# A change to a kernel

A Trainium2 kernel in raw Bass. Each change is traced through the code before it is run; then its result is given, and at the end why.

## The inputs

From the reference program:

~~~python
D_MODEL = 1024
BATCH = 1
SEQ = 512
DEPTH = 1
CHUNK = 64
N_META = 16
EPS = 1e-6
POOL_WIDTH = 512
POOL_GROUPS = 4
POOL_GROUP_DIM = POOL_WIDTH // POOL_GROUPS
POOL_WINDOWS = (2, 4, 8, 16)
GLA_HEADS = 4
GLA_DK = 64
GLA_DV = 128
GLA_KEY = GLA_HEADS * GLA_DK
GLA_VAL = GLA_HEADS * GLA_DV
GLA_GATE_RANK = 16
GLA_TAU = 16.0
D_FF = 4 * D_MODEL
IN_SIZES = (POOL_WIDTH, GLA_KEY, GLA_KEY, GLA_VAL, GLA_VAL, GLA_GATE_RANK, D_MODEL, D_MODEL)
N_IN = sum(IN_SIZES)
IN_SPLITS = [int(s) for s in np.cumsum(IN_SIZES)[:-1]]
MEM_LEN = 256
D_MIX = D_MODEL
D_RWKV = D_MIX // 2
D_CONV = D_MIX - D_RWKV
RWKV_HEAD = 64
RWKV_HEADS = D_RWKV // RWKV_HEAD
CONV_WIDTH = 31
DECAY_LORA = 64
AAA_LORA = 64
MV_LORA = 32
GATE_LORA = 128
XA_HEADS = 4
XA_HEAD_DIM = D_MODEL // XA_HEADS
D_FF_2 = -(-8 * D_MODEL // (3 * 256)) * 256
RMS_EPS = 1e-6
LN_EPS = 1e-5
GN_EPS = 64e-5
DECAY_SCALE = math.exp(-0.5)
N_RWKV_COLS = 3 * D_RWKV + DECAY_LORA + AAA_LORA + GATE_LORA
def setup_inputs(seed=0):
    out = dict(first_inputs(seed))
    for name, value in second_inputs(seed + 1).items():
        if name != "x":
            out[name + "_2"] = value
    return out
def setup_inputs(seed=0):
    import zlib
    import numpy as np
    out = dict(_drawn_inputs(seed))
    spreads = {}
    factors = {'b_gate': 3.307, 'gla_norm': 2.672, 'conv_ln_b_2': 4.667, 'k_k_2': 5.777, 'lnx_b_2': 5.768}
    for name, (base, spread) in spreads.items():
        noise = np.random.default_rng([zlib.crc32(name.encode()), seed]).standard_normal(out[name].shape)
        drawn = base * np.exp(spread * noise) if base else spread * noise
        out[name] = __import__('jax').numpy.asarray(drawn.astype(out[name].dtype))
    for name, factor in factors.items():
        out[name] = (out[name] * factor).astype(out[name].dtype)
    return out
~~~

## The kernel

This version passes the check below. Parts that the changes do not touch are left out, as marked.

~~~python
import concourse.bass as bass
from concourse import mybir
from contextlib import ExitStack
import math
P = 128
UNIT = 2048
DECAY = math.exp(-0.5)
CSH = 26
LAST = {1: 30, 2: 30, 3: 30 - CSH}
PFIRST = 3
TURNS_2 = """
aaaallaaasasxaxxXaXaaxXxXsxxxXnnnnXsXXlnsyyyyYnnYnyYnnnnnnYYnnnnsnnyyyYlYnlYnnnnnnsnnlnnsnnnnwtnltttwt
ttlltttwwtltttttwwttwwttttttttttlttttttltltttvttttlvvvllbbbbSbSzlzzzbZZbbbZZlbbbzzzNzNSlZNZZZNNNlSrr
rRRNrrrNRRRNNrrNNNRSNNNNNRRNNNNNSNNlNNNNllSNNSNNNNlN
# ... lines 15 to 24 stand in the diff
        ("conv_ln_g_2", 4), ("conv_ln_b_2", 4), ("w0_2", 4), ("a0_2", 4), ("k_k_2", 4), ("k_a_2", 4),
# ... lines 26 to 48 left out
def unit_list():
    u = []
    def t(tag, w, r0, nk, cols, width=128, kind="T"):
        u.append((tag, w, r0, nk, tuple(cols), width, kind))
    def pair(tag, w, c0, n, nk=8, r0=0):
        for i in range(n):
            t(tag, w, r0, nk, (c0 + 256 * i, c0 + 256 * i + 128))
    t("a", "w_in", 0, 8, (0, 128), 128, "K")
    t("a", "w_in", 0, 8, (256, 384))
    pair("k", "w_in", 768, 1)
# ... lines 59 to 65 stand in the diff
    pair("ga", "w_in", 2064, 4)
    pair("gb", "w_in", 3088, 4)
# ... lines 68 to 73 left out
    for i in range(7):
        t("p", "w_in_first_2", 0, 8, [1024 + 128 * P_ORDER[2 * i + j] for j in range(2)])
        if i == PFIRST - 1:
            for c in range(4):
# ... lines 78 to 83 stand in the diff
    pair("wq", "wq_2", 0, 4)
    pair("xo", "wo_2", 0, 4)
    for g in range(3):
# ... lines 87 to 89 left out
        pair("dn", "w_down_2", 0, 4, nt, 1024 * g)
    return u
# ... lines 92 to 98 stand in the diff
        self.new, self.sems, self.total, self.value = new, {}, {}, {}
    def up(self, sem, key, by=1):
        self.total[sem] = self.total.get(sem, 0) + by
        self.value[key] = (sem, self.total[sem])
        return self.handle(sem), by
# ... lines 104 to 115 left out
class Eng:
    def __init__(self, raw, letter, book, value):
        self.raw, self.letter, self.book, self.value, self.seen = raw, letter, book, value, {}
    def wait_ge(self, *keys):
        for key in keys:
            if key is None or self.value is None:
                continue
            sem, n = self.value[key]
            if n > self.seen.get(sem, 0):
                self.seen[sem] = n
                self.raw.wait_ge(self.book.handle(sem), n)
    def up(self, *key):
        stage = key[1] if key[0] == "mm" else key[0]
        return self.book.up(self.letter + "_" + stage.split(".")[0], key)
    def landed(self, sem, *key):
        return self.book.up("d_" + sem, key, 16)
    def mm(self, out_, l, x, start=True, stop=True):
# ... lines 133 to 135 left out
    def act(self, out_, in_, fn, scale=1.0, bias=0.0):
        return self.raw.activation(out_, in_, fn, bias=bias, scale=scale)
    def cp(self, out_, in_, scale=1.0):
        return self.raw.activation(out_, in_, mybir.ActivationFunctionType.Copy, scale=scale)
    def tt(self, out_, a, b, o):
        return self.raw.tensor_tensor(out_, a, b, o)
# ... lines 142 to 145 left out
    def stt(self, out_, a, s, b, o1, o2):
        return self.raw.scalar_tensor_tensor(out=out_, in0=a, scalar=s, in1=b, op0=o1, op1=o2)
    def dma(self, dst, src):
        return self.raw.dma_start(dst, src)
class Plan:
    def __init__(self):
        self.steps, self.bank, self.before = [], {}, {}
# ... lines 153 to 155 left out
        self.bgs, self.pace, self.rate, self.weight = [], {}, 1, {}
        self.unit, self.loaded, self.cut = 0, set(), set()
        self.turns, self.names, self.acts, self.seen = None, {}, 0, 0
        self.base = {}
        for n, u in enumerate(UNITS):
            self.base.setdefault(u[0], []).append(n)
    def put(self, *step):
        self.acts += 1
        self.steps.append(step)
    def take(self, pool, *key):
        b = self.pools[pool].pop(0)
        self.bank[key], self.before[key] = b, self.user.get(b)
        self.user[b] = key
    def rel(self, pool, *key):
        self.pools[pool].append(self.bank[key])
# ... lines 171 to 174 left out
    def mark(self, *key):
        self.acts += 1
        self.done.add(key)
    def has(self, *keys):
        return all(k in self.done for k in keys)
# ... lines 180 to 209 left out
    def drain(self, *gs):
        while any(g in self.bgs for g in gs) if gs else self.bgs:
            self.step(1)
    def begin(self, *gs):
        self.bgs += gs
    def load(self, n):
        if n < len(UNITS) and n not in self.loaded:
            self.loaded.add(n)
            self.put("load", n)
    def split(self, n):
        if n < len(UNITS) and n not in self.cut:
            self.cut.add(n)
            self.put("split", n)
    def next_unit(self, tag, ahead=True):
        n = self.unit
        self.unit += 1
        assert UNITS[n][0] == tag, (UNITS[n], tag)
        self.load(n)
        self.load(n + 1)
        self.split(n)
        if ahead:
            self.split(n + 1)
            self.load(n + 2)
        return n
    def tile(self, n, j, i, meta=False):
        tag = UNITS[n][0]
        what = "mw" if meta else "mm"
        if meta:
            self.take("D", "t." + tag + "_m", i)
        self.take("D", "t." + tag, i)
        self.put(what, n, j, i, 0)
        self.step(mid=True)
        self.put(what, n, j, i, 1)
        self.put("ev." + tag, i)
        if meta:
            self.rel("D", "t." + tag + "_m", i)
        self.rel("D", "t." + tag, i)
        self.step()
    def rows(self, n, i, name):
# ... lines 249 to 254 left out
    def pair(self, n, i0):
        tag = UNITS[n][0]
        for j in range(2):
            self.take("D", "t." + tag, i0 + j)
        for k in range(UNITS[n][3]):
            self.put("ko", n, i0, k)
# ... lines 261 to 266 left out
    def cols(self, name, pool="D"):
# ... lines 268 to 270 left out
    def spread(self, name, pool="D"):
        self.take(pool, name + ".s")
        self.put("spread", name)
        self.rel(pool, name + ".s")
def schedule():
    pl = Plan()
    put, mark, has = pl.put, pl.mark, pl.has
# ... lines 278 to 389 left out
        K = ("t.a" if h else "t.a_m", 2 + j)
# ... lines 391 to 412 left out
    bgp, bgm = bg_pool(), bg_mem()
    pl.begin(bgp, bgm)
    pl.pace[bgm] = 2
# ... lines 416 to 424 left out
        pl.tile(n, j, j, meta=True)
# ... lines 426 to 428 left out
    pl.drain(bgm)
    pl.two_bank_sets()
    pl.begin(bg_gla())
    for uu in range(2):
        n = pl.next_unit("v")
        pl.rows(n, 4, "m")
        for i in range(4):
# ... lines 436 to 459 stand in the diff
                pl.tile(n, j, 2 * uu + j)
        mark(tag)
    pl.drain()
    pl.one_bank_set()
    for uu in range(2):
# ... lines 465 to 473 left out
    for uu in range(1, 4):
        n = pl.next_unit("wo")
        for j in range(2):
            pl.tile(n, j, 2 * uu + j)
    put("gfg")
    def early():
# ... lines 480 to 492 stand in the diff
    ahead_ = early()
    for g in range(4):
        for uu in range(4):
            n = pl.next_unit("f1")
            i0 = 8 * g + 2 * uu
# ... lines 498 to 515 left out
        for uu in range(4):
# ... lines 517 to 560 left out
    def bg_conv():
# ... lines 562 to 580 left out
        for i in range(4):
            put("conv.sq", i)
# ... lines 583 to 589 stand in the diff
        for i in range(5):
            if i < 4:
                put("conv.scale", i)
# ... lines 593 to 732 left out
    def bg_mem2():
# ... lines 734 to 743 left out
        for uu in range(4):
# ... lines 745 to 748 left out
            for mt in range(2):
                pl.take("D", "t.vm", n, mt)
                for k in range(0, 8, 2):
                    put("rows", n, mt, "mem", k, k + 2)
                    if k == 6:
                        put("ev.vm", n, mt)
# ... lines 755 to 762 stand in the diff
            yield
        for uu in range(2):
            n = pl.next_unit("wa")
# ... lines 766 to 783 left out
    pl.follow(TURNS, c=bg_conv(), g=bg_conv_pool(), p=bg_prep(), h=bg_head(0), i=bg_head(1), f=bg_fin(), o=bg_out(), m=bg_mem2())
    due = 3
    for uu in range(2, 7):
# ... lines 787 to 819 left out
    def passes(tag, stat, tiles, nk, weave):
        i0 = 4 if tag != "dn" else 20
        for q in range(4):
            pl.take("D", "t." + tag, i0 + q)
        def part(q, h, k0=0, k1=nk):
            put("mh", *tiles[q], i0 + q, h, k0, k1)
# ... lines 826 to 842 left out
    def ahead(what, name, h, *ks):
# ... lines 844 to 854 left out
                    put("mh", *tiles[q], 4 + q, h, k, k + nk // (1 + h))
# ... lines 856 to 967 left out
    pl.follow(TURNS_2, a=bg_pass("wb", [(n, q) for q in range(4)], 4), s=bg_stat("o2.rs", "x3.rs"),
              x=bg_sum("o2", "o2.rs", 0), X=bg_operand("o2", 0), y=bg_sum("o2", "o2.rs", 1), Y=bg_operand("o2", 1),
              n=bg_next("wq", wq0), l=bg_weights(wq0, gu0 + 4), w=bg_tiles("wq", wq0 + 2, xo0, 4), t=bg_att(),
              v=bg_tiles("xo", xo0 + 1, xo0 + 2, 2), b=bg_pass("xo", [(xo0 + 2 + q // 2, q % 2) for q in range(4)], 8),
              S=bg_stat("xo.rs", "x4.rs"), z=bg_sum("xo", "xo.rs", 0), Z=bg_operand("xo", 0),
              r=bg_sum("xo", "xo.rs", 1), R=bg_operand("xo", 1), N=bg_next("gu", gu0))
    pl.turns_to_end()
    pl.unit = gu0 + 2
# ... lines 976 to 983 left out
        for uu in range(4 if g < 2 else 2):
# ... lines 985 to 998 left out
def program(nc, wstream, vecs, cf, cu, xT, metaT, memT, pmix, gup, wlr, wau, gupg, out, x2s, kvs):
    f32, f32r, u8 = mybir.dt.float32, mybir.dt.float32r, mybir.dt.uint8
    ALU, ACT = mybir.AluOpType, mybir.ActivationFunctionType
    MUL, ADD, SUB, MAX, MIN, POW = ALU.mult, ALU.add, ALU.subtract, ALU.max, ALU.min, ALU.pow
    pl = schedule()
    ctx = ExitStack()
    with ctx:
        def sb(name, shape, dt=f32):
            return ctx.enter_context(nc.sbuf_tensor(name, shape, dt))
        raw = [sb(f"raw{i}", [P, UNIT]) for i in range(2)]
        WH = [sb(f"wh{i}", [P, UNIT], f32r) for i in range(2)]
        WL = [sb(f"wl{i}", [P, UNIT], f32r) for i in range(2)]
# ... lines 1011 to 1021 stand in the diff
        cuts = [0, 8, 24, 34, 47, 55, 75]
# ... lines 1023 to 1046 left out
        def F(s, n=512):
            return ZF[:, place(s):place(s) + n]
        def R(s, n=512):
            return ZR[:, place(s):place(s) + n]
# ... lines 1051 to 1054 left out
        def vec(name, i=0):
            c = vcol(name) + i
            return V[:, c:c + 1]
# ... lines 1058 to 1077 left out
        def ps(*key):
            return banks[pl.bank[key]]
        def half(x, h):
            return x[:, 256 * h:256 * h + 256]
        def freed(*key):
            k = pl.before[key]
            if k and k[0] in ("fin.y1", "fin.yc"):
                return k[0:2]
            if k and k[0] in DIRECT:
                return DIRECT[k[0]]
            if k and k[0] == "xr.t":
                return ("xr.s", k[1][0:2], 7, 1)
            return k
# ... lines 1091 to 1093 left out
        RS528 = U[:, RS0:RS0 + 528]
# ... lines 1095 to 1101 stand in the diff
        xv = xT.rearrange("(k p) t -> p k t", p=P)
# ... lines 1103 to 1105 left out
        los = nc.dram_tensor("lo_scratch", (len(PIECES) * P, 1024), f32, kind="Internal").ap()
# ... lines 1107 to 1113 stand in the diff
        def a_ap(i):
# ... lines 1115 to 1126 left out
        Dm = [F(55), F(56)]
# ... lines 1128 to 1134 stand in the diff
        km_ap = [F(47 + i // 2)[:, (i % 2) * 256:(i % 2) * 256 + 256] for i in range(8)]
        vm_ap = [[F([51, 58, 59, 60][c])[:, mt * 256:mt * 256 + 256] for c in range(4)] for mt in range(2)]
        AC = [F(48 + i) for i in range(8)]
        def gate_parts(i, h):
            n0, n1 = ((16, 528), (0, 16))[h]
            if h:
                return n0, n1, sm[:, 32 * i:32 * i + 16], sm[:, 32 * i + 16:32 * i + 32]
# ... lines 1142 to 1150 stand in the diff
        def mem2_src(k):
# ... lines 1152 to 1154 left out
        def o_hl(i):
            return R(32 + i), R(40 + i if i < 7 else 63)
        def xr_hl(name, i):
# ... lines 1158 to 1164 stand in the diff
        def head_bufs(hp, hh):
# ... lines 1166 to 1178 left out
        sg, at, TC, TD, kkv, kp, Pp, nB = F(38), F(39), F(65), F(66), F(67), F(69), F(0), F(1)
# ... lines 1180 to 1228 left out
        def operand(tag, i, k, h=1):
            if tag in ("a", "k", "q", "v", "r", "ga", "gb"):
                xh, xl = xw(k)
                return xh[:, 16:528], xl[:, 16:528], ("in.x", k)
            if tag == "po":
                return R(34 + k), R(39 + k), ("in.mx", k)
            if tag == "go":
                return R(62 + k), R(29 + k), ("in.os", k)
            if tag == "wo":
                return R(8 + k), R(16 + k), ("in.m", k)
            if tag == "f1":
                return R(24 + k), R(32 + k), ("ffn.u", k)
            if tag == "f2":
                return R(40 + k), R(48 + k), ("ffn.h", i // 8 * 8 + k)
            if tag in ("cv", "p"):
                return R(8 + k), R(16 + k), ("mid.x", k)
            if tag == "wa":
# ... lines 1246 to 1254 stand in the diff
            if tag == "xo":
                return (*o_hl(k), ("att.o", k // 2, k % 2))
            if tag == "gu":
                return (*xr_hl("xo", k), ("xr.x", "xo", k, h))
            return R(32 + k), R(40 + k), ("swi.h", i // 8 * 8 + k)
# ... lines 1260 to 1268 left out
        def both(step):
            def pair(hp, *more):
                for hh in range(2):
                    step(hp, hh, *more)
# ... lines 1273 to 1277 left out
        def tensor(e):
            def dense(n, j, b, k, x, N, done=None, c0=0):
                _, _, _, nk, _, w, _ = UNITS[n]
                b = b[0:w, c0:c0 + N]
                c = (j * nk + k) * w
                lh, ll = WH[n % 2][:, c:c + w], WL[n % 2][:, c:c + w]
                xh, xl, key = x
                e.wait_ge(("w.hi", n, min(c // 1024, len(cut_list(n)) - 1)) if n in EARLY else None,
                          ("w.lo", n, min(c // 1024, len(cut_list(n)) - 1)), key)
                e.mm(b, lh, xh, start=(k == 0), stop=False)
                e.mm(b, lh, xl, start=False, stop=False)
                t = e.mm(b, ll, xh, start=False, stop=(k == nk - 1))
                if done and k == nk - 1:
                    t.then_inc(*e.up("mm", *done))
            def mm(n, j, i, half):
                tag, nk = UNITS[n][0], UNITS[n][3]
                K = ("t." + tag, i)
# ... lines 1295 to 1301 stand in the diff
                if k == 0 and h == 0:
                    e.wait_ge(freed(*K))
                if k == 0 and h == 1 and tag not in ("wq", "gu"):
# ... lines 1305 to 1307 left out
            def mh(n, j, i, h, k0, k1):
                for k in range(k0, k1):
                    part(n, j, i, k, h)
            def koh(n, i0, k, h):
# ... lines 1312 to 1319 left out
            def lr():
# ... lines 1321 to 1341 left out
            def mw(n, j, i, h):
                for k in range(8):
                    wide(n, j, i, k, h)
            def kw(n, i0, k):
# ... lines 1346 to 1361 left out
            def kt(n, j, i, k):
# ... lines 1363 to 1366 left out
            def ko(n, i0, k):
                tag = UNITS[n][0]
                for j in range(2):
# ... lines 1370 to 1376 stand in the diff
                K = ("t." + UNITS[n][0], n, i)
                b = ps(*K)
                if k0 == 0:
                    e.wait_ge(freed(*K))
                for k in range(k0, k1):
# ... lines 1382 to 1384 left out
                    e.wait_ge(("w.hi", n, k // 4) if n in EARLY else None, ("w.lo", n, k // 4), key)
# ... lines 1386 to 1390 left out
            def cols(s):
# ... lines 1392 to 1401 left out
            def spread(s):
                n = STAT[s][3]
                b, o = ps(s + ".s"), tn_of(s)
                e.wait_ge(freed(s + ".s"), (s + ".rt",))
                for i in range(nt_of(s)):
                    t = e.mm(b[:, i * 128:i * 128 + n], o[:, i:i + 1].to_broadcast([n, 128]), ident[0:n, 0:n])
                t.then_inc(*e.up("mm", s + ".s"))
            def idle(m):
                e.wait_ge(freed("idle"))
                for i in range(m):
                    e.mm(ps("idle")[:, 0:256], WH[0][:, 0:128], half(R(32), 0))
            def gla_gate(i, h):
# ... lines 1414 to 1484 left out
            def mix(g):
                e.wait_ge(freed("in.mx", g), ("in.pool", g), ("in.pm",))
                e.mm(ps("in.mx", g)[:, :], pmx[:, g * 128:(g + 1) * 128], F(43 + g)).then_inc(*e.up("mm", "in.mx", g))
# ... lines 1488 to 1496 left out
                e.mm(ps("prep.w", hp)[:, :], wau_sb[0:64, hs], F(36)[0:64, :]).then_inc(*e.up("mm", "prep.w", hp))
                e.wait_ge(freed("prep.a", hp))
                e.mm(ps("prep.a", hp)[:, :], wau_sb[64:128, hs], F(36)[64:128, :]).then_inc(*e.up("mm", "prep.a", hp))
# ... lines 1500 to 1516 left out
                halves(ps("prep.n", hp), TC, blk2).then_inc(*e.up("mm", "prep.n", hp))
            def prep_kn(hp):
                e.wait_ge(freed("prep.kn", hp), ("prep.pw", hp))
                per_head(ps("prep.kn", hp), tn[:, 36:44]).then_inc(*e.up("mm", "prep.kn", hp))
# ... lines 1521 to 1524 left out
                turn(ps("prep.vt", hp), F(VS[hp])).then_inc(*e.up("mm", "prep.vt", hp))
            def prep_turn(hp, c):
                e.wait_ge(freed("prep.t", hp, c), ("prep." + ("nB", "K", "P")[c], hp))
                turn(ps("prep.t", hp, c), (nB, F(KS[hp]), Pp)[c]).then_inc(*e.up("mm", "prep.t", hp, c))
# ... lines 1529 to 1658 left out
            def fin_y(hp):
# ... lines 1660 to 1669 left out
            def fin_var(hp):
                e.wait_ge(freed("fin.var", hp), ("fin.sq", hp))
                halves(ps("fin.var", hp), ND, blk2).then_inc(*e.up("mm", "fin.var", hp))
            def fin_rs(hp):
                e.wait_ge(freed("fin.rs", hp), ("fin.pw", hp))
                per_head(ps("fin.rs", hp), tn[:, 44:52]).then_inc(*e.up("mm", "fin.rs", hp))
            def fin_g(hp):
# ... lines 1677 to 1692 left out
            def att_out(g, d):
                b = ps("att.o", g, d)
                e.wait_ge(freed("att.o", g, d), ("att.t", g, 1), ("kv.v",))
                for mt in range(2):
                    t = e.mm(b[:, :], vm_ap[mt][g][:, d * 128:(d + 1) * 128], F(28 + 2 * (g % 2) + mt),
# ... lines 1698 to 1704 stand in the diff
                "prep.turn": prep_turn, "head.a": head_a, "head.pk": head_pk, "head.rt": head_rt, "head.qt": head_qt,
                "head.aa": head_aa, "head.tz": head_tz, "head.x": head_x, "head.z": head_z, "head.px": both(head_px),
                "head.gh": both(head_gh), "fin.y1": fin_y1, "fin.m": fin_m, "fin.n": fin_n, "fin.s": fin_s, "fin.yc": fin_yc, "fin.y": fin_y,
# ... lines 1708 to 1710 left out
        def scalar(e):
# ... lines 1712 to 1721 left out
            def split(n):
                for c, (a, b) in enumerate(cut_list(n)):
                    e.wait_ge(("w.in", n), used(n - 2))
                    e.cp(WH[n % 2][:, a:b], raw[n % 2][:, a:b]).then_inc(*e.up("w.hi", n, c))
# ... lines 1726 to 1740 left out
            def spread(s):
                acc, _, _, n, _, _, _, dst = STAT[s]
                if s + ".s" in DIRECT:
                    return
                e.wait_ge(("mm", s + ".s"), *BEFORE_SPREAD.get(s, []))
                e.cp(dst, ps(s + ".s")[:, 0:(nt_of(s) - 1) * 128 + n]).then_inc(*e.up(s + ".s"))
            def gla_gate(i, h):
# ... lines 1748 to 1790 left out
            def gla_out(i):
                for h in (2 * i, 2 * i + 1):
                    e.wait_ge(("mm", "gla.o", h), ("mm", "gla.kt", 1))
# ... lines 1794 to 1799 left out
            def mix(g):
                e.wait_ge(("mm", "in.mx", g), ("in.pool", 3))
# ... lines 1802 to 1809 stand in the diff
                e.act(F(39 + i), F(34 + i), ACT.Sigmoid).then_inc(*e.up("in.rsg", i))
            def ev_ga(i):
                T = (TMP, TMP2)[i % 2]
                e.wait_ge(("t.ga", i))
                e.act(T, T, ACT.Sigmoid).then_inc(*e.up("in.gs", i))
            def ev_gb(i):
                e.wait_ge(("t.gb", i))
                e.act(F(i), F(i), ACT.Sigmoid).then_inc(*e.up("in.gb", i))
            def og(h):
                e.wait_ge(("in.og", h), ("mm", "gla.o", 3))
                e.cp(R(62 + h), F(OS[h])).then_inc(*e.up("in.oh", h))
# ... lines 1821 to 1881 left out
            def prep_gates(hp):
# ... lines 1883 to 1885 left out
                e.act(at, ps("prep.a", hp)[:, :], ACT.Tanh, bias=hv[:, 4 + hp:5 + hp],
                      scale=0.5).then_inc(*e.up("prep.a", hp))
# ... lines 1888 to 1935 left out
            def fin_mu(hp):
                e.wait_ge(("mm", "fin.mu", hp))
                e.act(ND, ps("fin.mu", hp)[:, :], ACT.Square).then_inc(*e.up("fin.sq", hp))
                e.cp(M2, ps("fin.mu", hp)[:, :]).then_inc(*e.up("fin.mu", hp))
            def fin_g(hp):
                e.wait_ge(("fin.g", hp))
# ... lines 1942 to 1948 stand in the diff
            def ev_wb(i):
                e.wait_ge(("t.wb", i))
                for h in range(2):
                    squares(f"o2.rs{h}", i, half(YS[i], h))
            def evh_wb(i, h):
                e.wait_ge(("t.wb" if h else "t.wb.0", i))
# ... lines 1955 to 1961 stand in the diff
                                                 (("t.p", 13),), (("p.w", 12),), (("p.w", 13),)][k // 2])
                e.cp(mem2_hl(k)[0], mem2_src(k), scale=vec("mem_norm_g_2", k)).then_inc(*e.up("mem.h2", k))
            def xr_a(name, k, h):
                tag, _, new, _, g = XR[name]
                e.wait_ge(("xr.s", name, k, h), ("mm", tag + ".0", 7))
                e.cp(half(xr_hl(name, k)[0], h), half(F(k), h),
                     scale=vec("norm_gains_2", g + k)).then_inc(*e.up("xr.h", name, k, h))
                squares(f"{new}{h}", k, half(F(k), h))
            def att_score(h, tt):
                c = 16 * (h % 2) + 4 * tt
                e.wait_ge(("att.mx", h, tt), ("mm", "t.wb", 7))
# ... lines 1973 to 2025 left out
        def vector(e):
            def lo(key, dst, src, hi, *of):
                e.wait_ge(of)
                e.tt(dst, src, rb(hi), SUB).then_inc(*e.up(*key))
            def lo_scaled(key, dst, src, s, hi, *of):
                e.wait_ge(of)
                e.stt(dst, src, s, rb(hi), MUL, SUB).then_inc(*e.up(*key))
# ... lines 2033 to 2035 left out
            def split(n):
                if n in EARLY:
                    return
                for c, (a, b) in enumerate(cut_list(n)):
                    lo(("w.lo", n, c), WL[n % 2][:, a:b], raw[n % 2][:, a:b], WH[n % 2][:, a:b], "w.hi", n, c)
# ... lines 2041 to 2069 left out
            def cols(s):
# ... lines 2071 to 2089 left out
            def ev_v(n, i):
                uu = n - pl.base["v"][0]
# ... lines 2092 to 2111 left out
            def gla_gate(i, h):
# ... lines 2113 to 2171 left out
            def mix(g):
# ... lines 2173 to 2238 left out
            def x2(i):
                e.wait_ge(("mid.a.s",), ("mid.a.sq", i), ("mid.b.sq", i), ("mid.xh", i), ("mid.x", i))
                e.stt(F(i), F(i), vec("norm_final", i), RA, MUL, MUL).then_inc(*e.up("mid.x2", i))
            def tap_v(i, tap):
# ... lines 2243 to 2251 left out
                else:
                    e.wait_ge(("conv.v", i, tap - 1), ("mm", "t.p", 13) if i > 1 else None)
                    e.stt(CO[i], src, w_, acc, MUL, ADD).then_inc(*e.up("conv.acc", i))
            def conv_join():
                e.wait_ge(("conv.acc", 3), ("conv.g", 3, 30))
                e.tt(CO[3], CO[3], CP, ADD).then_inc(*e.up("conv.j"))
            def conv_mean():
                e.wait_ge(("mm", "conv.mean"))
                for i in range(3):
                    e.tt(CO[i], CO[i], ps("conv.mean")[:, :], SUB).then_inc(*e.up("conv.mt", i))
                e.tt(CO[3], CO[3], ps("conv.mean")[:, :], SUB).then_inc(*e.up("conv.mean"))
            def conv_scale(i):
# ... lines 2264 to 2271 stand in the diff
                e.ts(hv[:, 4:8], V[:, a0:a0 + 4], 0.5, MUL)
# ... lines 2273 to 2279 left out
            def p_mix(i):
                f, x = P_ORDER[i], F(PSLOT[P_ORDER[i]])
                e.wait_ge(("p.s", i))
                e.stt(x[:, 1:512], ZB[i % 2][:, 0:511], vec("mu_first_2", f), x[:, 1:512], MUL, ADD).then_inc(*e.up("p.w", i))
# ... lines 2284 to 2378 left out
            def fin_y(hp):
# ... lines 2380 to 2382 left out
            def fin_var(hp):
                e.wait_ge(("mm", "fin.var", hp))
                e.ts(tn[:, 44:52], ps("fin.var", hp)[:, 0:8], 1.0 / 64, MUL, s2=64e-5, o2=ADD).then_inc(*e.up("fin.var", hp))
            def fin_rs(hp):
                e.wait_ge(("mm", "fin.rs", hp), ("fin.mu", hp))
                e.stt(M2, M2, vec("lnx_g_2", hp), ps("fin.rs", hp)[:, :], MUL, MUL).then_inc(*e.up("fin.rs", hp))
            def fin_g(hp):
                e.wait_ge(("fin.rs", hp), ("prep.bo", hp))
                e.stt(M2, M2, vec("lnx_b_2", hp), F(VS[hp]), ADD, ADD).then_inc(*e.up("fin.t5", hp))
                e.wait_ge(("mm", "fin.g", hp), ("fin.t5", hp))
# ... lines 2393 to 2399 stand in the diff
            def evh_wb(i, h):
# ... lines 2401 to 2418 stand in the diff
                e.ts(vm_out[mt], ps("t.vm", n, mt)[:, 0:256], tn_of("mem.rs")[:, mt:mt + 1],
                     MUL).then_inc(*e.up("t.vm", n, mt))
            def xr_a(name, k, h):
# ... lines 2422 to 2425 left out
                e.wait_ge(("mm", f"{stat}{h}.s"), (f"{stat}{h}.sq", k), (tag if h or k < 4 else tag + ".0", k))
                e.stt(z, y, vec("norm_gains_2", g + k), sp, MUL, MUL).then_inc(*e.up("xr.a", name, k, h))
# ... lines 2428 to 2469 left out
            def end_b(_, i, h):
                if i % 2 == 0:
                    e.wait_ge(("end.a", i, h), ("xr.s", "xo", i, 1), ("xr.h", "xo", i, 1), ("x4.rs1.sq", i))
                    e.tt(half(F(i), h), half(F(i), h), half(AC[i], h), ADD).then_inc(*e.up("end.b", i, h))
            run(e, {
# ... lines 2475 to 2480 left out
                "conv.mean": conv_mean, "conv.scale": conv_scale, "conv.out": conv_out, "pset": pset, "ev.p": ev_p,
                "p.mix": p_mix, "prep.gates": prep_gates, "prep.scan": prep_scan,
# ... lines 2483 to 2489 stand in the diff
            })
        def gpsimd(e):
            def add_squares(s, n):
                if n and not (n == 7 and s in LATE):
                    acc, tmps = STAT[s][0], STAT[s][1]
                    e.wait_ge((s + ".sq", n), (s + ".acc", n - 1) if n > 1 else (s + ".sq", 0))
# ... lines 2496 to 2499 left out
            def cols(s):
# ... lines 2501 to 2544 left out
            def fin_var(hp):
                power(tn[:, 44:52], ("fin.pw", hp), "fin.var", hp)
            def ev_wb(i):
                for h in range(2):
                    add_squares(f"o2.rs{h}", i)
            def evh_wb(i, h):
                add_squares(f"o2.rs{h}", i)
            def mem_x(k):
                add_squares("mem.rs", k)
# ... lines 2554 to 2588 left out
        def sync(e):
            def load(n):
                sz = unit_size(UNITS[n])
                o = sum(unit_size(u) for u in UNITS[:n]) * P
                if n >= 2:
                    e.wait_ge(("w.hi" if n - 2 in EARLY else "w.lo", n - 2, len(cut_list(n - 2)) - 1),
                              ("mm", "t.v", n - 2, 4) if UNITS[n - 2][0] == "v" else None)
                e.dma(raw[n % 2][:, 0:sz],
                      wstream[o:o + P * sz].rearrange("(p n) -> p n", n=sz)).then_inc(*e.landed(f"w{n % 2}", "w.in", n))
# ... lines 2598 to 2606 left out
            def split(n):
                if n not in EARLY:
                    return
                for c, (a, b) in enumerate(cut_list(n)):
                    p = PIECES.index((n, c))
                    e.wait_ge(used(n - 2), ("early.out", p))
                    e.dma(rb(WL[n % 2][:, a:b]), los[p * P:p * P + P, :]).then_inc(*e.landed(f"wl{n % 2}{c}", "w.lo", n, c))
# ... lines 2614 to 2641 left out
            def x2(i):
# ... lines 2643 to 2648 left out
            def x2r():
                e.wait_ge(("mid.x2o", 7), ("fin.out", 3), ("mm", "fin.y", 3))
                for i in range(8):
                    e.dma(F(i), x2v[:, i, :]).then_inc(*e.landed(f"x{i}", "o2.xd", i))
            def mem_in():
                e.wait_ge(("in.x", 7), ("in.rs.sq", 7), ("mm", "t.lr", 0))
                e.dma(mraw.rearrange("p (k t) -> p k t", t=256),
                      memT.rearrange("(k p) t -> p k t", p=P)).then_inc(*e.landed("mem", "mem.in"))
            def mem_in2():
                for j, f in enumerate((56, 57, 47, 48)):
                    if j < 2:
                        e.wait_ge(("mid.hc", 2 + j))
                    else:
# ... lines 2662 to 2679 stand in the diff
                    e.dma(F([51, 58, 59, 60][c]), kvs[(4 + c) * P:(5 + c) * P, :]).then_inc(*e.landed("kvv", "kv.v"))
            def end_b(_, i, h):
                e.wait_ge(("end.b", i, h))
                e.dma(half(ov[:, i, :], h), half(F(i), h)).then_inc(*e.landed("out", "end.out", i, h))
# ... lines 2684 to 2713 left out
    for tag, w, r0, nk, cols, width, kind in unit_list():
# ... lines 2715 to 2734 left out
    M, H = {}, {"le": s % 64 <= t, "lt": s % 64 < t, "eq": s % 64 == t}
# ... lines 2736 to 2780 left out
~~~

## The check

Each version is built for the chip and then run in the instruction-level simulator with its race detector on. The run must end, and the outputs must be finite and agree with the reference within bounds. A version can fail by a data race, a semaphore race, a deadlock, NaN or inf, wrong values, a read of memory that it has not written, or a refusal by the build. The simulator fills memory that was never written with NaN and refuses most reads of bytes that still belong to an earlier tile.

## Change 1, to the kernel above

~~~diff
--- before.py
+++ after.py
@@ -15,10 +15,10 @@
 """
 TURNS = """
 ...pp.p..p....pg.pgg.pgg.gpg.pppc.g.ppccc.ccg.gpcgpg.hhcccgcghgcghc.ghgg.chccchcgggg..hccchgg.h.cpch
-gcgp.gpghpchcc.c.ch.gccg.hcpg.cpgmcphc..cpph.ppgcghpcp.hg.hpcphgiicmchmmmffgpmmpcmiiccpmmiiggpmiciii
-fcccpfgmgmfpmmfcmmfpgcfpimcfippfimmcimmpcpfgcpmcpcfhifiihpmfimchhmpighhigchmgmpcggifhcgicchcgphfmmmm
-gmfgpcfgffcmmgfcmhcgpfhgmgppfhcfpmpcmcpmchcpfhcfpfhhpfihificfmiiicichhiicihichcffffffficifiicfoioooi
-foifofofoiifofoofoofifoioffffoofffoofoffofofofoofoooffoooooooo
+gcgp.gpghpchcc.c.ch.gccg.hcpg.cpgmcphc..cpph.ppgcghpcp.hg.hpcphmgiicmchmmmffgpmmpcmiicmcpmmiigmgpmic
+imiifmcccmpfgmgmfpmmfcmmfpgcmfpimcfipmpfimmcimmpcpfmgcpmcpcmfhimfiimhpmfimchhmpigmhhmigchmgmpcgmgimf
+hcgmiccmhcmgphfmmmmgmfgpmcfmgffcmmgfcmhcgpmfhgmgppfmhcfpmpcmcpmchcmpfhmcfpmfhmhpfmihmifimcfmiiicmich
+hmiicimhichmcfffmffffmicifmiicfoioooifoifofofoiifofoofoofifoioffffoofffoofoffofofofoofoooffoooooooo
 """
 VECS = [("norm_mix", 8), ("pool_scale", 4), ("b_gate", 2), ("gla_norm", 4), ("norm_ffn", 8), ("norm_final", 8),
         ("mem_norm_g_2", 8), ("norm_gains_2", 48), ("mu_first_2", 14), ("conv_w_2", 124), ("conv_b_2", 4),
@@ -59,7 +59,6 @@
     pair("q", "w_in", 512, 1)
     for i in range(2):
         t("v", "w_in", 0, 8, (1024 + 256 * i,), 256, "M")
-    pair("km", "wkv_2", 0, 4)
     for i in range(2):
         t("po", "w_pool_out", 0, 4, [512 * i + 128 * j for j in range(4)])
     pair("r", "w_in", 1536, 2)
@@ -78,6 +77,7 @@
                 t("cv", "w_in_first_2", 0, 8, (128 * c, 512 + 128 * c))
     for i in range(4):
         t("vm", "wkv_2", 0, 8, (1024 + 256 * i,), 256, "M")
+    pair("km", "wkv_2", 0, 4)
     for half, tag in enumerate(("wa", "wb")):
         for i in range(2):
             t(tag, "w_out_2", 512 * half, 4, [512 * i + 128 * j for j in range(4)])
@@ -92,7 +92,7 @@
 def unit_size(u):
     return u[3] * len(u[4]) * u[5]
 UNITS = unit_list()
-EARLY = [n for n, u in enumerate(UNITS) if u[0] in ('cv', 'vm', 'wa', 'wb', 'wq') or u[0] == "p" and UNITS[n - 2][0] in ("p", "cv")]
+EARLY = [n for n, u in enumerate(UNITS) if u[0] in ('cv', 'vm', 'km', 'wa', 'wb', 'wq') or u[0] == "p" and UNITS[n - 4][0] in ("p", "cv")]
 PIECES = [(n, c) for n in EARLY for c in range(2)]
 class Book:
     def __init__(self, new):
@@ -436,24 +436,17 @@
             pl.rows(n, i, "x")
             if uu == 0 and i == 1:
                 pl.cols("mem.rs")
-            if uu == 0 and i == 2:
-                pl.spread("mem.rs")
+            if uu == 1:
+                pl.drain(bgp)
+                pl.take("D", "in.mx", i)
+                put("mix", i)
+                pl.rel("D", "in.mx", i)
         mark("v", uu)
-    pl.drain(bgp)
-    for uu in range(4):
-        n = pl.next_unit("km")
-        for j in range(2):
-            if j == 0:
-                pl.take("D", "in.mx", uu)
-                put("mix", uu)
-                pl.rel("D", "in.mx", uu)
-            pl.tile(n, j, 2 * uu + j)
     for uu in range(2):
         n = pl.next_unit("po")
         for j in range(4):
             pl.tile(n, j, 4 * uu + j)
-    pl.rate = 2
-    for tag, cnt in (("r", 2), ("ga", 4), ("gb", 4)):
+    for tag, cnt, pl.rate in (("r", 2, 3), ("ga", 4, 3), ("gb", 4, 2)):
         for uu in range(cnt):
             n = pl.next_unit(tag)
             for j in range(2):
@@ -480,13 +473,13 @@
         t = 0
         while True:
             for p in range(len(PIECES)):
-                if int(1.15 * p) == t - 4:
+                if p == t - 4:
                     put("early.out", p)
             for p in range(len(PIECES)):
-                if int(1.15 * p) == t:
+                if p == t:
                     put("early.in", p)
             for p in range(len(PIECES)):
-                if int(1.15 * p) == t - 3:
+                if p == t - 3:
                     put("early", p)
             t += 1
             yield
@@ -583,7 +576,7 @@
             yield
         pl.cols("conv.n", "M")
         yield
-        while not has(("vm", 3, 1)):
+        while not has(("vm", 3, 1), ("prep", 3)):
             yield
         pl.spread("conv.n", "M")
         yield
@@ -755,8 +748,25 @@
                         pl.rel("D", "t.vm", n, mt)
                         mark("vm", uu, mt)
                     yield
+        pl.spread("mem.rs", "M")
+        yield
+        for uu in range(4):
+            n = pl.next_unit("km", ahead=False)
+            pl.split(n + 1)
+            pl.load(n + 2)
+            yield
+            for j in range(2):
+                i = 2 * uu + j
+                pl.take("D", "t.km", i)
+                for k in range(0, 8, 2):
+                    put("mk", n, j, i, k, k + 2)
+                    if k == 6:
+                        put("ev.km", i)
+                        pl.rel("D", "t.km", i)
+                        mark("km", uu, j)
+                    yield
     def bg_out():
-        while not has(("conv",), ("vm", 3, 1)):
+        while not has(("conv",), ("km", 3, 1)):
             yield
         for i in range(4):
             put("cat", i)
@@ -1011,11 +1021,10 @@
         V = sb("vecs_sb", [P, NV + 34])
         C = sb("cf_sb", [P, NCF])
         U = sb("cu_sb", [P, NCU], u8)
-        mh = sb("mh", [P, 8, 16])
+        MR = sb("mr", [P, 256])[:, :]
+        mh, sm, km16 = MR[:, 0:128].rearrange("p (k t) -> p k t", t=16), MR[:, 128:192], MR[:, 192:256]
         msq = sb("msq", [P, 16])
         mrs = sb("mrs", [P, 16])
-        sm = sb("sm", [P, 64])
-        km16 = sb("km16", [P, 64])
         x_raw_m = mh
         tn = sb("tn", [P, 64])
         dsm3 = sb("dsm3", [P, 24])
@@ -1095,7 +1104,7 @@
         RS512 = U[:, RS0 + 528:NCU]
         lrs, vmeta, gup_sb, khm, wlr_sb = F(70, 528), F(33), F(72)[:, 0:256], F(72)[:, 256:512], F(71)[:, 256:512]
         ACC, TMP, RSTD, TMP2 = F(66), F(67), F(68), F(69)
-        RA, MR = F(63), F(38)[:, 256:512]
+        RA = F(63)
         cu_raw, pmx = F(55, NCU), F(54)
         gfg, hv, omu, hka = V[:, NV:NV + 8], V[:, NV + 8:NV + 16], V[:, NV + 16:NV + 30], V[:, NV + 30:NV + 34]
         rc4 = tn[:, 0:4]
@@ -1107,7 +1116,7 @@
         def early_slot(p):
             return 8 + 4 * (p % 4)
         mraw = F(0, 2048)
-        kv_out = [F(73), F(74), F(50)]
+        km_out = [F(40)[:, 0:256], F(40)[:, 256:512]]
         vm_out = [F(51)[:, 256:512], F(40)[:, 0:256]]
         ident = mat("ident")
         blk2 = c64(mat("blk"))[:, :, 0:1]
@@ -1128,7 +1137,7 @@
         WP = [F(i) for i in (51, 45, 46, 56, 57, 58, 42, 43)]
         SC = [F(62 + z) for z in range(4)]
         ZC = [F(47, 2168)[:, 542 * i:542 * (i + 1)] for i in range(4)]
-        CS = [64, 44, 22, 23]
+        CS, CR = [64, 44, 22, 23], [38, 39, 49, 50]
         CO, CP = [F(i) for i in CS], F(58)
         ZB = [F(42), F(43)]
         wau_sb, gupg_sb = F(40), F(41)
@@ -1142,9 +1151,6 @@
             return n0, n1, F([57, 62][i]), F([58, 63][i])
         def mem_src(k):
             return mraw[:, k * 256:(k + 1) * 256]
-        def mem_hl(k):
-            ks = slice((k % 2) * 256, (k % 2) * 256 + 256)
-            return R(4 + k // 2)[:, ks], R(k // 2)[:, ks]
         def mem2_hl(k):
             ks = slice((k % 2) * 256, (k % 2) * 256 + 256)
             return R([28, 68, 42, 43][k // 2])[:, ks], R([56, 57, 47, 48][k // 2])[:, ks]
@@ -1158,7 +1164,7 @@
             return R(16 + i), R([52, 53, 54, 55, 56, 57, 61, 62][i] if name == "o2" else 24 + i)
         XR = {"o2": ("t.wb", "o2.rs", "x3.rs", 8, 16), "xo": ("t.xo", "xo.rs", "x4.rs", 24, 32)}
         def cat_hl(i):
-            return R(CS[i]), R(47 + i)
+            return R(CS[i]), R(CR[i])
         def prep_bufs(hp):
             z = hp % 3
             return (*[F(i) for i in [(3, 5, 7, 2), (4, 6, 52, 59), (21, 72, 73, 74)][z]], dsm3[:, 8 * z:8 * z + 8])
@@ -1246,9 +1252,7 @@
                 return (*cat_hl(k), ("cat", k))
             if tag == "wb":
                 return R(RO[k]), R(VS[k]), ("fin.out", k)
-            if tag == "km":
-                return (*mem_hl(k), ("mem.x", k))
-            if tag == "vm":
+            if tag in ("vm", "km"):
                 return (*mem2_hl(k), ("mem.x2", k))
             if tag == "wq":
                 return (*xr_hl("o2", k), ("xr.x", "o2", k, h))
@@ -1295,7 +1299,13 @@
                 if half == 0:
                     e.wait_ge(freed(*K))
                 for k in range(nk // 2) if half == 0 else range(nk // 2, nk):
-                    dense(n, j, ps(*K), k, operand(tag, i, k), 256 if tag == "km" else 512, K)
+                    dense(n, j, ps(*K), k, operand(tag, i, k), 512, K)
+            def mk(n, j, i, k0, k1):
+                K = ("t.km", i)
+                if k0 == 0:
+                    e.wait_ge(freed(*K))
+                for k in range(k0, k1):
+                    dense(n, j, ps(*K), k, operand("km", i, k), 256, K)
             def part(n, j, i, k, h):
                 tag = UNITS[n][0]
                 K = ("t." + tag, i)
@@ -1370,7 +1380,7 @@
                     K = ("t." + tag, i0 + j)
                     if k == 0:
                         e.wait_ge(freed(*K))
-                    dense(n, j, ps(*K), k, operand(tag, i0 + j, k), 256 if tag == "km" else 512, K)
+                    dense(n, j, ps(*K), k, operand(tag, i0 + j, k), 512, K)
             def rows(n, i, name, k0=0, k1=8):
                 if name == "m":
                     return meta_rows(n, i)
@@ -1698,7 +1708,7 @@
                              start=(mt == 0), stop=(mt == 1))
                 t.then_inc(*e.up("mm", "att.o", g, d))
             run(e, {
-                "mm": mm, "idle": idle, "lr": lr, "mw": mw, "kw": kw, "kt": kt, "ko": ko, "mh": mh, "koh": koh, "rows": rows, "cols": cols, "spread": spread, "gla.gate": gla_gate,
+                "mm": mm, "idle": idle, "lr": lr, "mw": mw, "kw": kw, "kt": kt, "ko": ko, "mh": mh, "koh": koh, "mk": mk, "rows": rows, "cols": cols, "spread": spread, "gla.gate": gla_gate,
                 "gla.score": gla_score, "gla.turn": gla_turn, "gla.turnm": gla_turnm, "gla.state0": gla_state0,
                 "gla.state": gla_state, "gla.out": gla_out, "mix": mix, "conv.mean": conv_mean,
                 "prep.gates": prep_gates, "prep.norm": prep_norm, "prep.kn": prep_kn, "prep.vmm": prep_vmm,
@@ -1802,8 +1812,6 @@
                 e.cp(R(34 + g), ps("in.mx", g)[:, :], scale=vec("pool_scale", g)).then_inc(*e.up("in.mxh", g))
             def ev_po(i):
                 e.wait_ge(("mm", "t.po", i))
-                if i == 7:
-                    e.wait_ge(("kv.out", 1), ("kv.out", 2), ("kv.out", 3))
                 e.cp(F(43 + i), ps("t.po", i)[:, :]).then_inc(*e.up("t.po", i))
             def ev_r(i):
                 e.wait_ge(("t.r", i))
@@ -1942,7 +1950,7 @@
                 e.cp(R(RO[hp]), M2).then_inc(*e.up("fin.oh", hp))
             def cat(i):
                 e.wait_ge(("conv.res", i))
-                e.cp(cat_hl(i)[0], F(47 + i)).then_inc(*e.up("cat.h", i))
+                e.cp(cat_hl(i)[0], F(CR[i])).then_inc(*e.up("cat.h", i))
             def ev_wa(i):
                 e.wait_ge(("mm", "t.wa", i), ("conv.res", 3), ("p.w", 13))
                 e.cp(WP[i], ps("t.wa", i)[:, :]).then_inc(*e.up("t.wa", i))
@@ -1955,7 +1963,6 @@
                 squares(f"o2.rs{h}", i, half(YS[i], h))
             def mem_x(k):
                 e.wait_ge(("mem.in",))
-                e.cp(mem_hl(k)[0], mem_src(k), scale=vec("mem_norm_g_2", k)).then_inc(*e.up("mem.h", k))
                 squares("mem.rs", k, mem_src(k))
             def mem_x2(k):
                 e.wait_ge(("mem.in2", k // 2), *[(("mm", "head.rt", 0, 0), ("mm", "head.rt", 0, 1)),
@@ -2264,8 +2271,8 @@
                 e.wait_ge(("conv.n.s",), ("conv.n.sq", i), ("conv.mean",))
                 e.stt(CO[i], CO[i], vec("conv_ln_g_2", i), F(51), MUL, MUL).then_inc(*e.up("conv.x", i))
             def conv_out(i):
-                e.wait_ge(("conv.sg", i), ("conv.x", i), ("mm", "t.vm", pl.base["vm"][3], 1))
-                e.stt(F(47 + i), CO[i], vec("conv_ln_b_2", i), F(45 + i % 2), ADD, MUL).then_inc(*e.up("conv.res", i))
+                e.wait_ge(("conv.sg", i), ("conv.x", i))
+                e.stt(F(CR[i]), CO[i], vec("conv_ln_b_2", i), F(45 + i % 2), ADD, MUL).then_inc(*e.up("conv.res", i))
             def pset():
                 w0, a0, mu, ka = vcol("w0_2"), vcol("a0_2"), vcol("mu_first_2"), vcol("k_a_2")
                 e.ts(hv[:, 0:4], V[:, w0:w0 + 4], 0.5, MUL)
@@ -2393,7 +2400,7 @@
                 e.tt(M2, M2, ps("fin.g", hp)[:, :], MUL).then_inc(*e.up("fin.g", hp))
                 lo(("fin.out", hp), R(VS[hp]), M2, R(RO[hp]), "fin.oh", hp)
             def cat(i):
-                lo(("cat", i), cat_hl(i)[1], F(47 + i), cat_hl(i)[0], "cat.h", i)
+                lo(("cat", i), cat_hl(i)[1], F(CR[i]), cat_hl(i)[0], "cat.h", i)
             def ev_wb(i):
                 e.wait_ge(("mm", "t.wb", i), ("t.wa", i), ("fin.out", 3))
                 e.tt(YS[i], ps("t.wb", i)[:, :], WP[i], ADD).then_inc(*e.up("t.wb", i))
@@ -2401,18 +2408,11 @@
                 K = ("t.wb" if h else "t.wb.0", i)
                 e.wait_ge(("mm", *K), ("t.wa", i), ("fin.out", 3))
                 e.tt(half(YS[i], h), half(ps("t.wb", i), h), half(WP[i], h), ADD).then_inc(*e.up(*K))
-            def mem_x(k):
-                e.wait_ge(("mem.rs.sq", k))
-                lo_scaled(("mem.x", k), mem_hl(k)[1], mem_src(k), vec("mem_norm_g_2", k), mem_hl(k)[0], "mem.h", k)
             def mem_x2(k):
                 lo_scaled(("mem.x2", k), mem2_hl(k)[1], mem2_src(k), vec("mem_norm_g_2", k), mem2_hl(k)[0], "mem.h2", k)
-            def kv_tile(t):
-                if t >= 6:
-                    e.wait_ge(("kv.out", t // 2 - 3))
-                return half(kv_out[t // 2 % 3], t % 2)
             def ev_km(i):
-                e.wait_ge(("mm", "t.km", i), ("mem.rs.s",))
-                e.tt(kv_tile(i), ps("t.km", i)[:, 0:256], MR, MUL).then_inc(*e.up("t.km", i))
+                e.wait_ge(("mm", "t.km", i), ("mem.rs.s",), ("kv.out", i // 2 - 1, i % 2) if i >= 2 else ("kv.out", 7, 1) if i == 0 else None)
+                e.tt(km_out[i % 2], ps("t.km", i)[:, 0:256], MR, MUL).then_inc(*e.up("t.km", i))
             def ev_vm(n, mt):
                 uu = n - pl.base["vm"][0]
                 e.wait_ge(("mm", "t.vm", n, mt), ("mem.rs.rt",), ("kv.out", 3 + uu, mt) if uu else None)
@@ -2483,7 +2483,7 @@
                 "prep.decay": prep_decay, "prep.norm": prep_norm, "prep.kn": prep_kn, "prep.rk": prep_rk, "prep.v": prep_v, "prep.scale": prep_scale, "prep.shift": prep_shift,
                 "head.a": both(head_a), "head.pk": both(head_pk), "head.rt": both(head_rt),
                 "head.qt": both(head_qt), "head.x": both(head_x), "head.z": both(head_z), "fin.y1": fin_y1, "fin.m": both(fin_m), "fin.n": both(fin_n), "fin.s0": fin_s0, "fin.s": fin_s,
-                "fin.y": fin_y, "fin.var": fin_var, "fin.rs": fin_rs, "fin.g": fin_g, "cat": cat, "ev.wb": ev_wb, "evh.wb": evh_wb, "mem.x": mem_x, "mem.x2": mem_x2,
+                "fin.y": fin_y, "fin.var": fin_var, "fin.rs": fin_rs, "fin.g": fin_g, "cat": cat, "ev.wb": ev_wb, "evh.wb": evh_wb, "mem.x2": mem_x2,
                 "ev.km": ev_km, "ev.vm": ev_vm, "ev.wq": ev_wq,
                 "att.score": att_score, "att.out": att_out, "xr.a": xr_a, "xr.b": xr_b, "ev.gu": ev_gu, "ev.dn": ev_dn,
                 "evh.dn": evh_dn, "end.a": end_a, "end.b": end_b,
@@ -2662,18 +2662,16 @@
                         e.wait_ge(("conv.m", 0, 30), ("conv.acc", 1))
                     e.dma(F(f).rearrange("p (k t) -> p k t", t=256),
                           memT[256 * j:256 * j + 256, :].rearrange("(k p) t -> p k t", p=P)).then_inc(*e.landed(f"me{j}", "mem.in2", j))
-            def kv_store(p, *last):
-                e.wait_ge(last)
-                e.dma(kvs[p * P:p * P + P, :], kv_out[p % 3]).then_inc(*e.landed(f"kvo{p % 3}", "kv.out", p))
             def ev_km(i):
-                if i % 2:
-                    kv_store(i // 2, "t.km", i)
+                p, j = i // 2, i % 2
+                e.wait_ge(("t.km", i))
+                e.dma(kvs[p * P:p * P + P, 256 * j:256 * j + 256], km_out[j]).then_inc(*e.landed(f"kvm{j}", "kv.out", p, j))
             def ev_vm(n, mt):
                 p = 4 + n - pl.base["vm"][0]
                 e.wait_ge(("t.vm", n, mt))
                 e.dma(kvs[p * P:p * P + P, 256 * mt:256 * mt + 256], vm_out[mt]).then_inc(*e.landed(f"kvv{mt}", "kv.out", p, mt))
             def kvr():
-                e.wait_ge(("kv.out", 1), ("kv.out", 2), ("kv.out", 3), ("kv.out", 7, 0), ("kv.out", 7, 1), ("mm", "t.wa", 7), ("t.wb", 7))
+                e.wait_ge(("kv.out", 3, 0), ("kv.out", 3, 1), ("kv.out", 7, 0), ("kv.out", 7, 1), ("mm", "t.wa", 7), ("t.wb", 7))
                 e.dma(F(47, 2048).rearrange("p (s n) -> p s n", n=512),
                       kvs[0:512, :].rearrange("(s p) n -> p s n", p=P)).then_inc(*e.landed("kvk", "kv.k"))
                 for c in range(4):
~~~

### Trace

1. The hunks, in order.
- `TURNS`: more `m` turns, for the longer `bg_mem2`.
- `unit_list`: the `km` units move from after `v` to after `vm`.
- `EARLY`: gains `km`; the `p` test becomes `UNITS[n - 4]`.
- Schedule: `mix` moves into the `v` loop; `spread("mem.rs")` and the `km` tiles move to `bg_mem2`; `pl.rate` is set per tag.
- `early()`: spacing 1.15 becomes 1.
- `bg_conv`: spread of `conv.n` also needs the mark `("prep", 3)`. `bg_out` needs `("km", 3, 1)`.
- `MR` becomes a tensor [P, 256] that also holds `mh`, `sm`, `km16`.
- `km_out` = both halves of F(40); `CR` = [38, 39, 49, 50] replaces 47..50 for conv results and `cat` low parts.
- `mem_hl`, `mem.h`, vector `mem_x`, `kv_out`, `kv_store` removed; `km` reads `mem2_hl`; new tensor step `mk`.
- `ev_po` loses its `kv.out` waits, `conv_out` its `t.vm` wait.
- New `ev_km` on vector and sync, semaphores `kvm0`, `kvm1`; `kvr` waits on `("kv.out", 3, 0/1)`.

2. `EARLY` and `PIECES`. The tail order is p0, p1, p2, cv×4, p3..p6, vm×4, km×4, wa×2, wb×2, wq×4.
- p0: four back is a unit before the group (unprinted tags); p1, p2 and p0 see no `p` or `cv` if none precedes them. p2 was early under `n - 2` (p0) and now is not.
- p3 sees cv0, p6 sees cv3, so p3..p6 stay early.
- Old count 4+5+4+2+2+4 = 21 units, 42 pieces; new 4+4+4+4+2+2+4 = 24 units, 48 pieces. `los` is sized by `len(PIECES)`.
- Old last `early.out`: t = int(1.15·41)+4 = 51. New: 47+4 = 51. The same number of turns suffices.
- Slot `8 + 4 * (p % 4)`: piece p+4 enters at t = p+4, after `early.out` of p is put in that same turn. The waits of those steps are left out.

3. Does the vector write of `km_out[i % 2]` follow the DMA that last read it?
- i = 0 writes F(40)[:, 0:256], which is `vm_out[1]`; it waits `("kv.out", 7, 1)`, the last store from there (p = 4+3, mt = 1).
- i = 2 waits `("kv.out", 0, 0)`, the store of i = 0; i = 5 waits `("kv.out", 1, 1)`, from i = 3; i = 7 waits `("kv.out", 2, 1)`, from i = 5. Each matches.
- `d_kvm0` goes 16, 32, 48, 64. The store of i+2 waits `("t.km", i+2)`, which follows the wait on the store of i, so one DMA is in flight per semaphore. The Trainium skill, "DMA: Bandwidth & Descriptors", asks for one semaphore per in-flight slot; that holds.
- `kvr` waits for 64 on both, which covers rows 0:512 of `kvs`, columns 0:256 and 256:512.

4. i = 1 has no third wait and writes F(40)[:, 256:512]. `wau_sb` is F(40), and TensorE reads it: `e.mm(ps("prep.w", hp)[:, :], wau_sb[0:64, hs], ...)` and `wau_sb[64:128, hs]`. With 128 columns per `hp`, hp = 2, 3 use 256:512. The passing version overwrote only 0:256 (hp = 0, 1). Is prep 3 finished with it?
- The write waits `("mm", "t.km", 1)`. Matmuls complete in program order (the Trainium skill, "PSUM — Partial Sum Buffer"), so the wait covers the reads if the gates of hp = 3 are put before km tile 1.
- `bg_mem2` has no printed `has(("prep", ...))`. The order comes from `TURNS`.
- The km part takes 1 + 4·9 = 37 `m` turns, the last of the string. Counted back from the end, the 37th lies at `gmfpgmf...` just after `hfmmmm` in the third changed line: line four holds 9, and line three from `mmmm` on holds 4+1+1+1+2+1+1+1+1+1+1+1+1+1+1+1+1+1+1 = 22, plus one more in `cmpm`, 23. Total 32, so the first estimate is too late: the start is five `m` earlier, near the end of line two (`gmgimf`, then `gm`, `cm`, `cm`).
- Tile 1 ends about 10 turns later, near `mmmmgmfgpm`. About 15 `p` turns remain after that. Roughly 59 precede, so about 74 in all; at some 18 a pair, prep 3 starts about 18 from the end, and its gates come first. The margin is a few turns, in the right direction. The body of `bg_prep` is left out, so this is an estimate.

5. `MR` aliasing. The scalar `spread` writes `dst` after `("mm", "mem.rs.s")`; 256 columns, (2−1)·128+128, fit [P, 256]. In the first block `mh`, `sm`, `km16` serve the meta rows and `gate_parts`; the spread now runs after the `vm` tiles. Their last readers there are unprinted, but many semaphore chains lie between (`mid.x`, `t.p`). `ev_km` reads `MR` behind `("mem.rs.s",)`. Space: 128+64+64 = 256 floats before and after. The spread's source `tn_of("mem.rs")` is still live: `ev_vm` reads it in the same phase.

6. `CR`. `sg, at = F(38), F(39)` are prep buffers; `conv_out(0)`, `(1)` now overwrite them.
- The mark `("prep", 3)` puts `conv.out` after every prep step, so VectorE readers precede it in program order; the waits that cover them are in lines left out.
- ScalarE writes `at`; `conv_out` waits `("conv.sg", i)` from ScalarE, put later than those writes.
- A GpSimd or later reader of `sg`, `at` would sit in lines left out.
- i = 2, 3 keep F(49), F(50). The removed wait on `t.vm` guarded 47 and 48, low parts in `mem2_hl`; `conv_out` no longer writes those.
- `cat` runs in place, `R(CR[i])` from `F(CR[i])`, behind `cat.h`.

7. Lifetime of `mem2_hl`: slots 28, 68, 42, 43, 56, 57, 47, 48 must now last through km.
- `WP` includes 56, 57, 42, 43; `ev_wa` waits `("mm", "t.wa", i)`, and `wa` is put after `("km", 3, 1)`, so in-order matmul completion covers it.
- `kvr` writes F(47, 2048) behind `("mm", "t.wa", 7)`.
- Other writers of 28 and 68 do not appear in the printed lines before `att`.

8. `mk`. Operands are float32r pairs, N = 256, `start=(k == 0)`, `freed` at k0 = 0, signal at k = 7. The weight waits use pieces c//1024: j = 0 piece 0, j = 1 piece 1, both `w.hi` and `w.lo`. `spread` on pool "M" waits `freed`.

9. Removed waits. `ev_po` guarded F(50) against a `kv_out` store that is gone. Vector `mem_x` was a reader of `mraw`; ScalarE `squares` remains, at `mem.rs.sq`. `ev_gb` territory F(0..3) is written after `v` and `po` matmuls, with `cols("mem.rs")` on TensorE earlier, which follows the squares. `mix` keeps `("in.pool", g)`, `("in.pm",)` and `drain(bgp)`; it writes R(34+g) while `v` matmuls run, and the slots of `xw` are unprinted.

10. Weighing. No printed line gives a certain fault. Possible ones, by likelihood: a race or overwrite on F(40)[:, 256:512] against prep 3, then on F(38)/F(39), then on R(34+g) from the earlier `mix`. The riskiest is the i = 1 write, closed by `("mm", "t.km", i)` with in-order matmuls, given the turn order estimated in step 4. The forecast is a pass, with a data race as the next most likely result.

Verdict before the run: it passes the check (chance of passing: 66 in 100).

### Result

The version passed the check.

## Why change 1 passed

A near version was refused for a read of bytes that conflict with another tensor:

~~~text
RuntimeError: Attempt to read data for sbuf tensor zf47 (id: 28) accessed memory that's potentially conflicting with
  - zr47 (line 1043, 
~~~

From that version to this one:

~~~diff
--- before.py
+++ after.py
@@ -2401,5 +2401,5 @@
                 lo(("fin.out", hp), R(VS[hp]), M2, R(RO[hp]), "fin.oh", hp)
             def cat(i):
-                lo(("cat", i), cat_hl(i)[1], F(47 + i), cat_hl(i)[0], "cat.h", i)
+                lo(("cat", i), cat_hl(i)[1], F(CR[i]), cat_hl(i)[0], "cat.h", i)
             def ev_wb(i):
                 e.wait_ge(("mm", "t.wb", i), ("t.wa", i), ("fin.out", 3))
~~~

The change moves the conv results from slots 47..50 to `CR = [38, 39, 49, 50]`, because 47 and 48 hold `mem2_hl` low parts that `km` now needs for longer. The writer and both readers had to move together. `conv_out` writes `F(CR[i])`, the ScalarE `cat` reads `F(CR[i])`, and the line that keeps the VectorE side right is `lo(("cat", i), cat_hl(i)[1], F(CR[i]), cat_hl(i)[0], "cat.h", i)`. It follows `conv_out` on the same engine and waits `cat.h`, which waits `("conv.res", i)`.

The near version kept `F(47 + i)` there. For i = 2, 3 that is 49, 50, equal to `CR`. For i = 0, 1 it is 47, 48, which `conv_out` no longer writes. Slot 47 is last written by `mem_x2` as `mem2_hl(k)[1]`, that is `R(47)`, for k = 4, 5. The message fits this pair: it names a read of `zf47` conflicting with `zr47`, by `cuts = [0, 8, 24, 34, 47, 55, 75]` likely the F and R tensors that start at slot 47 and also hold slot 48; the read is likely at i = 0.

The deciding rule comes from the check and the message: most reads are refused where the bytes were last written under another tensor's name. In the earlier passing kernel the same line was protected by `conv_out` writing `F(47 + i)` first. On a chip the near version would likely subtract from `mem` low parts and give wrong values; not run.

The trace in hindsight. Step 6 decided it: `conv_out` and `cat` both use `F(CR[i])`, and 47, 48 belong to `mem2_hl`.

Step 4 miscounts. "line four holds 9": it holds 6 `m` turns. "23" for line three from `mmmm` on: it holds 25, so the total is 31, not 32, and the 37th from the end lies six `m` before the first of `mmmm`, near the end of line two, as the step concludes. "About 15 `p` turns remain", "59 precede" and "74 in all" are false too: after `mmmm` 10 `p` turns remain, 48 precede, and the string holds 58. The margin against prep 3 was therefore a guess.

Steps 4, 5, 6, 7 and 9 rested on left-out lines. The pass settles, for the simulator's run only, the doubts on `F(40)[:, 256:512]`, `F(38)`/`F(39)`, `MR` and `R(34 + g)`.

To carry over. When a change moves a result to new slots, list every reader of the old slot expression on every engine and check, index by index, that it reads the slot and the name (`F` or `R`) that the moved writer now writes.
